# A change to a kernel

A Trainium2 kernel in raw Bass. Each change is traced through the code before it is run; then its result is given, and at the end why.

## The inputs

From the reference program:

~~~python
D_MODEL = 1024
BATCH = 1
SEQ = 256
DEPTH = 1
CHUNK = 64
Q_BLOCK = 128
HEAD_DIM = 64
N_HEADS_A = 8
N_HEADS_B = 8
N_IDX_HEADS = 8
IDX_DIM = 64
MAX_SELECTED_KEYS = 256
ROT_DIM = HEAD_DIM // 4
ROPE_THETA = 500000.0
N_EXPERTS = 32
TOP_K = 4
D_EXPERT = D_MODEL
SWIGLU_LIMIT = 7.0
SWIGLU_ALPHA = 1.702
EXPERT_BLOCK = 256
RMS_EPS = 1e-6
PROJ_WIDTHS = (N_HEADS_A * HEAD_DIM, HEAD_DIM, HEAD_DIM, N_IDX_HEADS * IDX_DIM, IDX_DIM, N_IDX_HEADS, N_HEADS_B * HEAD_DIM, N_HEADS_B * HEAD_DIM, N_HEADS_B * HEAD_DIM, D_MODEL, D_MODEL)
D_PROJ = sum(PROJ_WIDTHS)
kernel_name = 'hybrid_dsa_stickbreak_moe_block'
_drawn_inputs = setup_inputs
def setup_inputs(seed: int = 0) -> dict:
    key = jax.random.key(seed)
    ks = jax.random.split(key, 16)
    def normal(k, shape, scale):
        return jax.random.normal(k, shape, jnp.float32) * scale
    L = DEPTH
    wa = N_HEADS_A * HEAD_DIM
    wb = N_HEADS_B * HEAD_DIM
    return {
        'x': normal(ks[0], (BATCH, SEQ, D_MODEL), 1.0),
        'norm_mix_g': 1.0 + normal(ks[1], (L, D_MODEL), 0.02),
        'w_in': normal(ks[2], (L, D_MODEL, D_PROJ), D_MODEL ** -0.5),
        'q_norm_g': 1.0 + normal(ks[3], (L, HEAD_DIM), 0.02),
        'k_norm_g': 1.0 + normal(ks[4], (L, HEAD_DIM), 0.02),
        'w_proj_a': normal(ks[5], (L, wa, D_MODEL), wa ** -0.5),
        'w_proj_b': normal(ks[6], (L, wb, D_MODEL), wb ** -0.5),
        'w_out': normal(ks[7], (L, D_MODEL, D_MODEL), D_MODEL ** -0.5),
        'norm_ffn_g': 1.0 + normal(ks[8], (L, D_MODEL), 0.02),
        'w_router': normal(ks[9], (L, D_MODEL, N_EXPERTS), D_MODEL ** -0.5),
        'b_router': normal(ks[10], (L, N_EXPERTS), 0.01),
        'w_gate_up': normal(ks[11], (L, N_EXPERTS, D_MODEL, 2 * D_EXPERT), D_MODEL ** -0.5),
        'b_gate_up': normal(ks[12], (L, N_EXPERTS, 2 * D_EXPERT), 0.01),
        'w_down': normal(ks[13], (L, N_EXPERTS, D_EXPERT, D_MODEL), D_EXPERT ** -0.5),
        'b_down': normal(ks[14], (L, N_EXPERTS, D_MODEL), 0.01),
    }
def setup_inputs(seed=0):
    import zlib
    import numpy as np
    out = dict(_drawn_inputs(seed))
    spreads = {}
    factors = {'q_norm_g': 7.078, 'k_norm_g': 5.212, 'b_gate_up': 8.0, 'b_down': 8.0}
    for name, (base, spread) in spreads.items():
        noise = np.random.default_rng([zlib.crc32(name.encode()), seed]).standard_normal(out[name].shape)
        drawn = base * np.exp(spread * noise) if base else spread * noise
        out[name] = jnp.asarray(drawn.astype(out[name].dtype))
    for name, factor in factors.items():
        out[name] = (out[name] * factor).astype(out[name].dtype)
    return out
~~~

## The kernel

This version passes the check below. Parts that the changes do not touch are left out, as marked.

~~~python
from contextlib import ExitStack
import numpy as np
import concourse.bass as bass
from concourse import mybir
F32 = mybir.dt.float32
BF16 = mybir.dt.bfloat16
I32 = mybir.dt.int32
U32 = mybir.dt.uint32
ALU = mybir.AluOpType
ACT = mybir.ActivationFunctionType
AX_X = mybir.AxisListType.X
P = 128
D = 1024
KC = D // P
SEQ = 256
TB = SEQ // P
# ... lines 17 to 24 left out
NE = 32
TOPK = 4
SLOTS = 64
GU, DN = 4, 2
TURNS = GU + DN
PLACES = 12
HALVED = (10, 11)
BREAK = 16
OB = SEQ // SLOTS - 1
# ... lines 34 to 36 left out
ALPHA = 1.702
# ... lines 38 to 44 left out
C_ID, C_SLOT, C_ADM, C_CAUSAL, C_OFF, C_EYE = 0, 128, 256, 768, 1152, 1156
# ... lines 46 to 49 left out
def shape_constants():
# ... lines 51 to 59 left out
    for b in range(TB):
        t = b * P + p
        key = np.arange(SEQ)[None, :]
        c[:, C_ADM + b * SEQ:C_ADM + (b + 1) * SEQ] = np.where(key < (t // CHUNK + 1) * CHUNK, 0.0, NEG)
# ... lines 64 to 67 left out
    ang = np.arange(SEQ, dtype=np.float32)[:, None] * freq[None, :]
# ... lines 69 to 75 left out
    c[:, C_EYE:C_EYE + NE] = (p % NE == np.arange(NE)[None, :]) & (p < 3 * NE)
    return c
def hybrid_block(nc, x, norm_mix_g, w_in, q_norm_g, k_norm_g, w_proj_a, w_proj_b, w_out,
                 norm_ffn_g, w_router, b_router, w_gate_up, b_gate_up, w_down, b_down, consts, out):
    with ExitStack() as ctx:
        def sb(name, shape, dt=F32):
            return ctx.enter_context(nc.sbuf_tensor(name, shape, dt))
        def sem(name):
            return ctx.enter_context(nc.semaphore(name))
# ... lines 85 to 102 left out
        wide_router = once[:, 832:832 + KC * NE + P - NE]
# ... lines 104 to 111 left out
        OBT = sb("OBT", [P, NP2, SEQ])
        bias3 = sb("bias3", [3 * NE, 2 * FF], BF16)
        BG = norm_pair[:, 0:2048]
        WR = wide_router[:, 0:KC * NE].rearrange("p (k e) -> p k e", k=KC)
# ... lines 116 to 134 left out
        gm = hTf = gflat[:, 0:512]
        u1 = tu = actb = gflat[:, 512:1024]
        act_fours = actb.rearrange("p (j h) -> p h j", h=4)
        sg, ysb = gflat[:, 1024:1536], gflat[:, 1536:2048]
        hT = hTf.rearrange("p (c r s) -> p c r s", c=4, r=2)
        ofl = cst[:, C_ADM:C_OFF]
        GT = ofl[:, 0:256]
        OH = ofl[:, 256:384].rearrange("p (b s) -> p b s", b=TB)
        PG = ofl[:, 384:640].rearrange("p (b s) -> p b s", b=TB)
        RK = ofl[:, 640:704].rearrange("p (e b) -> p e b", b=TB)
        GE = ofl[:, 704:768].rearrange("p (e b) -> p e b", b=TB)
        rkc, gtc = ofl[:, 768:770], ofl[:, 770:772]
# ... lines 147 to 152 stand in the diff
        EX = obf[:, 656:720].rearrange("p (b e) -> p b e", b=TB)
        GPAD = obf[:, 720:976].rearrange("p (b e) -> p b e", b=TB)
        AS = sb("AS", [P, TB, NE], BF16)
        before, every = tab[:, 0, :], tab[:, 1, :]
        CNT = sb("CNT", [P, 1], I32)
        SELE = sb("SELE", [3 * NE, SLOTS], BF16)
        ONEB = sb("ONEB", [3 * NE, SLOTS], BF16)
        ident = cst[:, C_ID:C_ID + P]
# ... lines 161 to 164 left out
        adm = cst[:, C_ADM:C_ADM + TB * SEQ].rearrange("p (b s) -> p b s", b=TB)
# ... lines 166 to 170 left out
        eye3 = cst[0:3 * NE, C_EYE:C_EYE + NE]
        Pp = ctx.enter_context(nc.psum_tensor("Pp", [P, 2, 512], F32))
        Ap = ctx.enter_context(nc.psum_tensor("Ap", [P, 4, 512], F32))
        Bp = ctx.enter_context(nc.psum_tensor("Bp", [P, 2, 512], F32))
        Gps, Ups, Yps, Tps = Pp[:, 0, :], Pp[:, 1, :], Bp[:, 0, :], Bp[:, 1, :]
        Rps = Bp[:, 0, 0:3 * NE].rearrange("p (z e) -> p z e", z=3)
        in_c, in_id, in_v, in_b, in_r = (sem(n) for n in ("in_c", "in_id", "in_v", "in_b", "in_r"))
        y_zero, in_bd = sem("y_zero"), sem("in_bd")
        in_x = [sem(f"in_x{b}") for b in range(TB)]
        unit_in = [sem(f"unit_in{u}") for u in range(14)]
        first_lo, first_hi = sem("first_lo"), sem("first_hi")
        place_full = [sem(f"place_full{i}") for i in range(PLACES)]
        gu_used, dn_used = sem("gu_used"), sem("dn_used")
        in_gp, g_pr = sem("in_gp"), sem("g_pr")
        v_chain = sem("v_chain")
        a_chain = sem("a_chain")
        g_chain = sem("g_chain")
        bias_ok, a_bsp, v_bsp = sem("bias_ok"), sem("a_bsp"), sem("v_bsp")
        in_g, p_half, m_gn, a_gn = sem("in_g"), sem("p_half"), sem("m_gn"), sem("a_gn")
        a_sq, v_ms, p_rt, v_xr = sem("a_sq"), sem("v_ms"), sem("p_rt"), sem("v_xr")
        g_tab, g_wr, v_hs = sem("g_tab"), sem("g_wr"), sem("v_hs")
        m_xt, a_xt, v_xt = sem("m_xt"), sem("a_xt"), sem("v_xt")
        m_half, a_half = sem("m_half"), sem("a_half")
        v_roti, v_rota = sem("v_roti"), sem("v_rota")
        m_ti, v_ti, m_ta, v_ta = sem("m_ti"), sem("v_ti"), sem("m_ta"), sem("v_ta")
        m_sc, a_relu, v_sum = sem("m_sc"), sem("a_relu"), sem("v_sum")
        m_lg, v_lg, a_ex, v_pr = sem("m_lg"), sem("v_lg"), sem("a_ex"), sem("v_pr")
        m_pt, v_pt, m_pv, v_pv = sem("m_pt"), sem("v_pt"), sem("m_pv"), sem("v_pv")
        m_bz, a_bl, v_bs = sem("m_bz"), sem("a_bl"), sem("v_bs")
        m_bc, v_ba, a_bp, m_bv, a_bo = sem("m_bc"), sem("v_ba"), sem("a_bp"), sem("m_bv"), sem("a_bo")
        a_sig, m_mg, v_mg, m_wo = sem("a_sig"), sem("m_mg"), sem("v_mg"), sem("m_wo")
        m_lr, v_tk, a_ge, v_as, m_rk, v_rk = (sem(n) for n in ("m_lr", "v_tk", "a_ge", "v_as", "m_rk", "v_rk"))
        m_g, a_g, v_gp = sem("m_g"), sem("a_g"), sem("v_gp")
        m_g0, d_x0, gu_first = sem("m_g0"), sem("d_x0"), sem("gu_first")
        d_oh, m_ga, d_xt, m_gu = sem("d_oh"), sem("m_ga"), sem("d_xt"), sem("m_gu")
        a_xg, m_tx = sem("a_xg"), sem("m_tx")
        d_gm, a_sg, d_act, m_ht, d_ht = sem("d_gm"), sem("a_sg"), sem("d_act"), sem("m_ht"), sem("d_ht")
        d_loc, d_pg = sem("d_loc"), sem("d_pg")
        m_gt, a_gt, m_y, a_y = sem("m_gt"), sem("a_gt"), sem("m_y"), sem("a_y")
        o_full, o_pe, o_dve, o_act, o_loc = (sem(n) for n in ("o_full", "o_pe", "o_dve", "o_act", "o_loc"))
        m_end, v_out, a_out, outs = sem("m_end"), sem("v_out"), sem("a_out"), sem("outs")
# ... lines 212 to 230 left out
        def dn_src(e, s):
            return w_down[0, e, s * 4 * P:(s + 1) * 4 * P, :].rearrange("(p h) n -> p (h n)", h=4)
        def two_slots(i):
            return slot(2 * i, 0, 4096)
# ... lines 235 to 240 stand in the diff
            return sum(by_rows(i) for i in range(e + 1))
        def features(t, k):
            return t[:, (k // 4) * 512:(k // 4 + 1) * 512].rearrange("p (m j h) -> p m h j", m=2, h=2)[:, (k % 4) // 2, k % 2, :]
# ... lines 244 to 250 stand in the diff
        block = ctx.enter_context(nc.Block())
        @block.sync
        def _(sp):
            for b in range(TB):
                sp.dma_start(X[:, b, :], x[0, b * P:(b + 1) * P, :]).then_inc(in_x[b], 16)
            sp.dma_start(ident, consts[:, C_ID:C_ID + P]).then_inc(in_id, 16)
            def load_first_unit():
                dst, src = units[0][0]
                sp.dma_start(dst[:, 0:4, :], src[:, 0:4, :]).then_inc(first_lo, 16)
                sp.dma_start(dst[:, 4:KC, :], src[:, 4:KC, :]).then_inc(first_hi, 16)
            def load_unit(u):
# ... lines 262 to 268 stand in the diff
                if u >= 3:
                    sp.wait_ge(m_half, 4 if u == 3 else 2 if u == 4 else 2 * (u - 1))
                if u:
                    load_unit(u)
# ... lines 273 to 283 left out
                    load_unit(u + 6)
                if u == 4:
                    sp.dma_start(gpair[:, :].rearrange("p (s h) -> p s h", h=2),
                                 norm_ffn_g[0].rearrange("(s p h) -> p s h", p=P, h=2)).then_inc(in_gp, 16)
# ... lines 288 to 294 stand in the diff
                    sp.wait_ge(m_gu, e0 + 1)
                elif i < TURNS - 1:
                    sp.wait_ge(dn_used, e0 * (DN - 1) + i - GU + 1)
# ... lines 298 to 304 stand in the diff
            sp.wait_ge(v_pv, 2)
            sp.wait_ge(a_bo, NP2)
            for turn in range(1, 4):
                load(turn)
            sp.wait_ge(m_mg, KC)
            load(4)
            load(5)
            load(6)
            sp.wait_ge(y_zero, 1)
            for hf in range(2):
                sp.dma_start(ysb[64 * hf:64 * hf + NE, :], b_down[0, :, hf * 512:(hf + 1) * 512]).then_inc(in_bd, 16)
            load(7)
            sp.wait_ge(bias_ok, 2)
            load_half(10, 0)
            load_half(11, 0)
# ... lines 320 to 323 left out
            load_half(10, 1)
            sp.wait_ge(m_rk, TB)
            load_half(11, 1)
            sp.wait_ge(gu_first, 1)
            load_half(PLACES, 0)
            released(PLACES)
            load_half(PLACES, 1)
            for turn in range(PLACES + 1, TURNS * BREAK + PLACES):
                released(turn)
                load(turn)
            sp.wait_ge(v_rk, 1)
            most = sp.value_load(CNT[0:1, 0:1], min_val=0, max_val=SEQ)
            with sp.If(most > SLOTS):
                for turn in range(TURNS * BREAK, TURNS * BREAK + PLACES):
                    sp.wait_ge(place_full[turn % PLACES], full_count(turn))
                with sp.Fori(0, NE) as e:
                    sp.wait_ge(o_pe, e * (6 * OB) + 1)
                    for d in range(GU):
                        sp.dma_start(places[d], gu_src(e, d)).then_inc(o_full, 16)
                    for s in range(DN):
                        sp.dma_start(places[GU + s], dn_src(e, s)).then_inc(o_full, 16)
# ... lines 345 to 353 stand in the diff
            sp.wait_ge(outs, 64)
        @block.gpsimd
        def _(pool):
            nc.gpsimd.memset(mhalf[:, :], -0.5).then_inc(p_half, 1)
# ... lines 358 to 361 left out
            nc.gpsimd.memset(wide_router[:, KC * NE:], 0.0)
# ... lines 363 to 374 left out
            nc.gpsimd.tensor_tensor(WR[:, :, :], WR[:, :, :], g_neg.unsqueeze(2).to_broadcast([P, KC, NE]), ALU.mult)\
# ... lines 376 to 381 left out
        def _(pe):
            mm, tr = nc.tensor.matmul, nc.tensor.transpose
# ... lines 384 to 392 left out
            def token_half(u, b, n):
                if b == 0:
                    pe.wait_ge(unit_in[u], 16 * len(units[u]))
                bank = half_bank()
                for k in range(KC):
                    last = mm(bank[:, 0:n], XT[:, k, b * P:(b + 1) * P], uview(u, n)[:, k, :],
                              start=k == 0, stop=k == KC - 1)
                close_half(last)
            def column_half(u, hf):
                if hf == 0:
                    pe.wait_ge(unit_in[u], 16)
                bank = half_bank()
                for t in range(2):
                    for k in range(KC):
                        c = (2 * hf + t) * P
                        last = mm(bank[:, t * SEQ:(t + 1) * SEQ], uview(u)[:, k, c:c + P], XT[:, k, :],
# ... lines 409 to 412 left out
            tr(Bp[:, 1, 0:2 * KC], gst[:, :], ident[0:2 * KC, 0:2 * KC]).then_inc(m_gn, 1)
            for b in range(TB):
                pe.wait_ge(v_xr, b + 1)
                for i in range(2):
                    for k in range(4 * i, 4 * i + 4):
                        last = tr(Ap[:, 2 * b + i, (k % 4) * P:(k % 4 + 1) * P], XR[:, b, k * P:(k + 1) * P], ident)
                    last.then_inc(m_xt, 1)
            def first_half(b):
                bank = half_bank()
                for k in range(KC):
# ... lines 423 to 430 left out
                    last = mm(bank, XT[:, k, b * P:(b + 1) * P], uview(0)[:, k, :], start=k == 0, stop=k == KC - 1)
# ... lines 432 to 437 left out
            def query_key_transposes(q0, kbank):
                for b in range(TB):
                    for j in range(NP2):
                        tr(Ap[:, q0 + j // 2, (j % 2) * SEQ + b * P:(j % 2) * SEQ + (b + 1) * P],
                           TM[:, b, (QI if q0 == 0 else QA) + j * P:][:, 0:P], ident)
                    last = tr(kbank[:, b * P:(b + 1) * P], KD[:, b, 0:P] if q0 == 0 else KD[:, b, P:2 * P], ident)
                return last
            pe.wait_ge(v_roti, 1)
            query_key_transposes(0, Ap[:, 2, :]).then_inc(m_ti, 1)
            def head_products(qT, kT, b, base, nk):
                for j in range(NP2):
                    for r in range(2):
                        h = slice(64 * r, 64 * r + 64)
                        if nk == SEQ:
                            dst = Ap[:, 2 * r + j // 2, (j % 2) * SEQ:(j % 2 + 1) * SEQ]
                        else:
                            dst = Ap[:, base + r, j * P:(j + 1) * P]
                        last = mm(dst, qT[h, j, b * P:(b + 1) * P], kT[h, 0:nk], start=True, stop=True)
                return last
            def b_logits(p):
                if p >= 1:
                    pe.wait_ge(a_bo, p)
                for r in range(2):
                    h = slice(64 * r, 64 * r + 64)
                    mm(Bp[:, r, 0:SEQ], KBT[h, p, 0:P], QBT[h, p, :], start=True, stop=False, skip_group_check=True)
                for r in range(2):
                    h = slice(64 * r, 64 * r + 64)
                    last = mm(Bp[:, r, SEQ:384], KBT[h, p, P:SEQ], QBT[h, p, P:SEQ], start=False, stop=False,
                              skip_group_check=True)
                last.then_inc(m_bz, 1)
            def b_sums(p):
                pe.wait_ge(v_bs, p + 1)
                for r in range(2):
                    mm(Bp[:, r, 0:384], lneg, SPt[:, r, :], start=False, stop=False, skip_group_check=True)
                    last = mm(Bp[:, r, P:SEQ], oneg, SPt[:, r, SEQ:384], start=False, stop=True,
                              skip_group_check=True)
                last.then_inc(m_bc, 1)
            def b_values(p):
                pe.wait_ge(a_bp, p + 1)
                for r in range(2):
                    c = slice((2 * p + r) * HD, (2 * p + r + 1) * HD)
                    mm(Bp[64 * r:64 * r + 64, 0, 0:SEQ], VBt[:, 0, c], ET[:, r, 0:SEQ], start=True, stop=False,
# ... lines 480 to 506 left out
            head_products(QIT, KIT, 1, 0, SEQ).then_inc(m_sc, 1)
# ... lines 508 to 519 left out
            head_products(QAT, KAT, 1, 0, SEQ).then_inc(m_lg, 1)
# ... lines 521 to 548 left out
            for c in range(KC):
# ... lines 550 to 553 left out
                for ab, (u, o) in enumerate(((10, OAT), (11, OBT))):
                    pe.wait_ge(unit_in[u], 16)
                    for j in range(NP2):
                        last = mm(Pp[:, c % 2, ab * SEQ:(ab + 1) * SEQ], urows(u)[:, j, c * P:(c + 1) * P],
                                  o[:, j, :], start=j == 0, stop=j == NP2 - 1)
                last.then_inc(m_mg, 1)
            def out_projection(b, hf, c0=0, c1=KC):
                for c in range(c0, c1):
                    if b == 0 and hf == 0:
# ... lines 563 to 565 left out
                    last = mm(Ap[:, 2 * b + hf, :], XT[:, c, b * P:(b + 1) * P],
                              urows(12 + c // 4)[:, c % 4, hf * 512:(hf + 1) * 512], start=c == 0, stop=c == KC - 1)
                if c1 == KC:
                    last.then_inc(m_wo, 1)
            def turn_h(b, i):
                pe.wait_ge(v_hs, 2 * b + i + 1)
                bank = Bp[:, i, :] if b == 0 else Ap[:, i, :]
                for k in range(4 * i, 4 * i + 4):
                    last = tr(bank[:, (k % 4) * P:(k % 4 + 1) * P], X[:, b, k * P:(k + 1) * P], ident)
                last.then_inc(m_xt, 1)
            def router_products(b, i):
                pe.wait_ge(a_xt, 9 + 2 * b + i)
                for k in range(4 * i, 4 * i + 4):
                    last = mm(Pp[:, 0, b * P:(b + 1) * P], XT[:, k, b * P:(b + 1) * P],
                              wide_router[:, k * NE:k * NE + P],
# ... lines 581 to 596 left out
            mm(Rps[:, 0, :], before, AS[:, 0, :], start=True, stop=True, skip_group_check=True).then_inc(m_rk, 1)
            router_products(1, 0)
            turn_h(1, 1)
            def gather_first(b, r):
                for k in range(4 * r, 4 * r + 4):
                    last = mm(first_tokens(r)[:, k % 4, :], features(X[:, b, :], k), OH[:, b, :],
                              start=b == 0 and k == 0, stop=b == 1, skip_group_check=True)
                return last
            def biases():
                for q in range(4):
                    mm((Gps, Ups)[q // 2][64 * (q % 2):64 * (q % 2) + 64, :], SELE[:, :],
# ... lines 608 to 611 left out
            mm(Rps[:, 1, :], every, AS[:, 0, :], start=False, stop=False, skip_group_check=True)
            mm(Rps[:, 2, :], every, AS[:, 0, :], start=False, stop=False, skip_group_check=True)
            gather_first(0, 1)
            pe.wait_ge(v_as, 2)
            mm(Rps[:, 1, :], before, AS[:, 1, :], start=False, stop=True, skip_group_check=True)
            mm(Rps[:, 2, :], every, AS[:, 1, :], start=False, stop=True, skip_group_check=True).then_inc(m_rk, 1)
# ... lines 618 to 622 left out
            gather_first(1, 1).then_inc(m_ga, 1)
            def turn_first_gates():
                pe.wait_ge(v_gp, 1)
                for b in range(TB):
                    last = tr(Yps[:, b * P:(b + 1) * P], GPAD[:, b, :], ident)
                last.then_inc(m_g, 1)
            def gather(out_bank):
                for k in range(KC):
                    for b in range(TB):
                        last = mm(out_bank[:, at_slots(k):at_slots(k) + SLOTS], features(X[:, b, :], k), OH[:, b, :],
                                  start=b == 0, stop=b == 1)
                return last
            def gather_rows(out_bank):
                for b in range(TB):
                    for r in range(2):
                        last = mm(out_bank[64 * r:64 * r + 64, :], OH[:, b, :], X[:, b, r * 512:(r + 1) * 512],
                                  start=b == 0, stop=b == 1, skip_group_check=True)
                return last
            def turn_rows(e):
                pe.wait_ge(a_xg, row_gathers(e))
                for c in range(4):
                    last = tr(Tps[:, c * P:(c + 1) * P], features(xg, c), ident)
                last.then_inc(m_tx, 1)
            def gate_up(w, k):
                for q in range(4):
# ... lines 648 to 671 stand in the diff
                pe.wait_ge(place_full[turn % PLACES], full_count(turn))
                return places[turn % PLACES]
            def gather_expert(e):
                pe.wait_ge(d_oh, e + 2)
                if by_rows(e):
                    gather_rows(Tps).then_inc(m_ga, 1)
                else:
                    gather(Tps).then_inc(m_ga, 1)
            def add_h():
                for b in range(TB):
                    for hf in range(2):
                        mm(Ap[:, 2 * b + hf, :], ident, X[:, b, hf * 512:(hf + 1) * 512], start=False, stop=False,
                           skip_group_check=True)
            def scatter_expert(e):
                pe.wait_ge(a_y, e + 1)
                pe.wait_ge(a_gt, e + 1)
                for b in range(TB):
                    scatter(b)
            def overflow():
                with pe.Fori(0, NE) as e:
                    with pe.Fori(0, OB) as j:
                        n = e * OB + j
                        pe.wait_ge(o_dve, n * 5 + 1)
                        gather(Tps).then_inc(o_pe, 1)
                        pe.wait_ge(o_dve, n * 5 + 2)
                        pe.wait_ge(o_full, e * (TURNS * 16) + TURNS * 16)
                        biases()
                        for k in range(KC):
                            last = gate_up(places[k // 2][:, (k % 2) * 2048:(k % 2 + 1) * 2048], k)
                        last.then_inc(o_pe, 1)
                        pe.wait_ge(o_dve, n * 5 + 4)
                        turn_act().then_inc(o_pe, 1)
                        pe.wait_ge(o_dve, n * 5 + 5)
                        for s in range(DN):
                            last = down(places[GU + s], s)
                        last.then_inc(o_pe, 1)
                        turn_gates().then_inc(o_pe, 1)
                        pe.wait_ge(o_act, n * 3 + 3)
                        for b in range(TB):
# ... lines 711 to 717 stand in the diff
                    biases()
                else:
                    pe.wait_ge(d_x0, 1)
                for k in range(KC):
# ... lines 722 to 728 stand in the diff
                    if k == KC - 1:
# ... lines 730 to 735 stand in the diff
                    gather_expert(e + 1)
                if e == 0:
                    pe.wait_ge(a_g, 1)
                    pe.wait_ge(in_bd, 32)
                    for b in range(TB):
                        scatter(b, start=True)
                elif e != BREAK:
                    scatter_expert(e - 1)
                pe.wait_ge(d_act, e + 1)
                turn_act().then_inc(m_ht, 1)
                if e + 1 < NE and by_rows(e + 1):
                    turn_rows(e + 1)
                if e == NE - 6:
                    add_h()
                pe.wait_ge(d_pg, e + 1)
# ... lines 751 to 757 stand in the diff
            scatter_expert(BREAK - 1)
            pe.wait_ge(v_rk, 1)
            most = pe.value_load(CNT[0:1, 0:1], min_val=0, max_val=SEQ)
            with pe.If(most > SLOTS):
# ... lines 762 to 773 stand in the diff
            chain = [0]
            def link(ins):
                chain[0] += 1
                ins.then_inc(v_chain, 1)
# ... lines 778 to 817 left out
            for b in range(TB):
                dve.wait_ge(m_xt, 2 * b + 2)
                V.tensor_tensor(XT[:, 4:KC, b * P:(b + 1) * P], Ap[:, 2 * b + 1, :].rearrange("p (k t) -> p k t", k=4),
# ... lines 821 to 839 left out
            V.tensor_copy(QIT, Ap[:, 0:2, :].rearrange("p a (j t) -> p (a j) t", j=2))
            V.tensor_copy(KIT, Ap[:, 2, 0:SEQ]).then_inc(v_ti, 1)
# ... lines 842 to 881 left out
            def mask_logits(b, nk, src, count):
                dve.wait_ge(m_lg, count)
                L = W1[:, 0:NH * nk].rearrange("p (h s) -> p h s", h=NH)
                link(V.tensor_tensor(L, src, MB[:, b:b + 1, 0:nk].to_broadcast([P, NH, nk]), ALU.add))
# ... lines 886 to 906 left out
            def out_of_bank(sem_, count, dst, src, done):
                dve.wait_ge(sem_, count)
                V.tensor_copy(dst, src).then_inc(done, 1)
            index_scores(1, SEQ, 1)
            dve.wait_ge(m_ta, 1)
            V.tensor_copy(QAT[:, :, :], Ap[:, 2:4, :].rearrange("p a (j t) -> p (a j) t", j=2))
            V.tensor_copy(KAT[:, :], Bp[:, 0, 0:SEQ]).then_inc(v_ta, 1)
            select_keys(1, SEQ)
            index_scores(0, P, 2)
            b_softplus(0)
            mask_logits(1, SEQ, Ap[:, :, :].rearrange("p a (j s) -> p (a j) s", j=2), 1)
# ... lines 918 to 920 left out
            normalise(SEQ, 1)
            b_argument(1)
            out_of_bank(m_pt, 1, W2, Ap[:, :, :].rearrange("p a n -> p (a n)"), v_pt)
            b_softplus(2)
            b_argument(2)
            out_of_bank(m_pv, 1, OAT[:, :, P:SEQ], Ap[:, 0, :].rearrange("p (j q) -> p j q", j=NP2), v_pv)
            mask_logits(0, P, Ap[:, 2:4, :].rearrange("p a (j s) -> p (a j) s", j=NP2), 2)
# ... lines 928 to 930 left out
            out_of_bank(m_pt, 2, W2[:, 0:1024], Ap[:, 0:2, :].rearrange("p a n -> p (a n)"), v_pt)
            out_of_bank(m_pv, 2, OAT[:, :, 0:P], Ap[:, 2, :].rearrange("p (j q) -> p j q", j=NP2), v_pv)
# ... lines 933 to 942 left out
            V.memset(ysb, 0.0).then_inc(y_zero, 1)
            def add_residual(b, hf):
                dve.wait_ge(m_wo, 2 * b + hf + 1)
                h = X[:, b, hf * 512:(hf + 1) * 512]
                V.tensor_tensor(h, h, Ap[:, 2 * b + hf, :], ALU.add).then_inc(v_hs, 1)
                dve.wait_ge(v_hs, 2 * b + hf + 1)
            def sum_squares(b, hf):
                h = X[:, b, hf * 512:(hf + 1) * 512]
                link(V.tensor_tensor_reduce(gm, h, h, 1.0, 0.0, ALU.mult, ALU.add, sm[:, 2 * b + hf:2 * b + hf + 1]))
# ... lines 952 to 956 left out
            def route(b):
                dve.wait_ge(m_lr, b + 1)
                link(V.scalar_tensor_tensor(out=LGT[:, b, :], in0=Pp[:, 0, b * P:b * P + NE], scalar=nrm[:, b:b + 1],
# ... lines 960 to 972 left out
            def gates(b):
# ... lines 974 to 977 left out
                V.tensor_scalar(GPAD[:, b, 0:NE], EX[:, b, :], sm[:, 6 + b:7 + b], None, ALU.mult)
                V.tensor_scalar(GPAD[:, b, 64:64 + NE], EX[:, b, :], sm[:, 6 + b:7 + b], None, ALU.mult)
# ... lines 980 to 1011 left out
            def take_tokens():
                for r in range(2):
                    last = V.tensor_tensor(xT[:, :, r, :], Tps.rearrange("p (c r s) -> p c r s", c=4, r=2)[:, :, r, :],
                                           gpair[:, 4 * r:4 * r + 4].unsqueeze(2).to_broadcast([P, 4, SLOTS]), ALU.mult)
                return last
            def select_expert(e):
                dve.wait_ge(m_ga, e)
                select_slots(RK[:, e, :]).then_inc(d_oh, 1)
            def spread_expert(e):
                if e:
                    dve.wait_ge(m_gt, e)
                spread_gates(RK[:, e, :], GE[:, e, :]).then_inc(d_pg, 1)
            def take_first():
                for r, (taken, done) in enumerate(((m_g0, d_x0), (m_ga, d_xt))):
# ... lines 1026 to 1029 left out
            def take_expert(e):
                if by_rows(e):
                    dve.wait_ge(m_tx, row_gathers(e))
                else:
                    dve.wait_ge(m_ga, e + 1)
# ... lines 1035 to 1041 stand in the diff
                dve.wait_ge(d_loc, e * 2 + 1)
                V.scalar_tensor_tensor(out=tu, in0=u1, scalar=1.0, in1=gm, op0=ALU.add, op1=ALU.mult)\
                    .then_inc(d_loc, 1)
                dve.wait_ge(d_loc, e * 2 + 2)
                dve.wait_ge(a_sg, e + 1)
                V.tensor_tensor(actb, tu, sg, ALU.mult).then_inc(d_act, 1)
            def turned_expert(e):
                dve.wait_ge(m_ht, e + 1)
                V.tensor_copy(hTf, Yps).then_inc(d_ht, 1)
            def overflow():
                dve.wait_ge(m_gt, BREAK)
                with dve.Fori(0, NE) as e:
                    with dve.Fori(0, OB) as j:
# ... lines 1055 to 1066 left out
                        V.tensor_scalar(gm, Gps, LIMIT, None, ALU.min).then_inc(o_dve, 1)
                        V.tensor_scalar(u1, Ups, LIMIT, -LIMIT, ALU.min, ALU.max).then_inc(o_loc, 1)
                        dve.wait_ge(o_loc, n * 3 + 2)
                        V.scalar_tensor_tensor(out=tu, in0=u1, scalar=1.0, in1=gm, op0=ALU.add, op1=ALU.mult)\
# ... lines 1071 to 1073 left out
                        V.tensor_tensor(actb, tu, sg, ALU.mult).then_inc(o_dve, 1)
                        dve.wait_ge(o_pe, n * 6 + 4)
                        V.tensor_copy(hTf, Yps).then_inc(o_dve, 1)
            def expert(e):
                spread_expert(e)
                if e + 1 < NE and e + 1 != BREAK:
                    select_expert(e + 1)
                swiglu_expert(e)
                turned_expert(e)
                if e + 1 < NE and e + 1 != BREAK:
                    take_expert(e + 1)
            dve.wait_ge(g_pr, 1)
            take_first()
            for b in range(TB):
                last = gates(b)
            last.then_inc(v_gp, 1)
            dve.wait_ge(v_gp, 1)
            for e in range(BREAK):
                expert(e)
            dve.wait_ge(v_rk, 1)
            most = dve.value_load(CNT[0:1, 0:1], min_val=0, max_val=SEQ)
            with dve.If(most > SLOTS):
# ... lines 1096 to 1103 stand in the diff
        @block.scalar
        def _(act):
            A = nc.scalar.activation
            nh = [0]
            def evacuate(*parts):
                act.wait_ge(m_half, nh[0] + 1)
                bank = Pp[:, nh[0] % 2, :]
                for i, (dst, a, n, scale) in enumerate(parts):
                    src = bank[:, a:a + n]
                    if len(dst.shape) == 3:
                        src = src.rearrange("p (j t) -> p j t", t=dst.shape[2])
                    ins = A(dst, src, ACT.Copy, scale=scale)
# ... lines 1116 to 1120 left out
            A(XR[:, 1, :], X[:, 1, :], ACT.Square, accum_out=sm[:, 1:2]).then_inc(a_sq, 1)
            act.wait_ge(m_gn, 1)
            A(gains[:, :], Bp[:, 1, 0:2 * KC], ACT.Copy, scale=-0.5).then_inc(a_gn, 1)
            act.wait_ge(a_gn, 1)
            for b in range(TB):
                act.wait_ge(m_xt, 2 * b + 1)
                for k in range(4):
                    A(XT[:, k, b * P:(b + 1) * P], Ap[:, 2 * b, k * P:(k + 1) * P], ACT.Copy,
                      scale=g_mix[:, k:k + 1]).then_inc(a_xt, 1)
# ... lines 1130 to 1134 left out
            A(bias3[:, :], BG[0:3 * NE, :], ACT.Copy).then_inc(a_bsp, 1)
# ... lines 1136 to 1138 left out
            A(bias3[64:96, :], BG[64:96, :], ACT.Copy).then_inc(a_bsp, 1)
            evacuate((TM[:, 0, QA:QA + 512], 0, 512, 1.0))
            A(bias3[32:64, :], BG[32:64, :], ACT.Copy).then_inc(a_bsp, 1)
# ... lines 1142 to 1144 left out
            A(bias3[64:96, :], BG[64:96, :], ACT.Copy).then_inc(bias_ok, 1)
            def relu(b, n, count):
                act.wait_ge(m_sc, count)
                A(W1[:, 0:n], Ap[:, 0:n // 512, :].rearrange("p a n -> p (a n)"), ACT.Relu).then_inc(a_relu, 1)
            def b_log(p):
                act.wait_ge(m_bz, p + 1)
                A(ET, Bp[:, :, 0:384], ACT.Abs).then_inc(a_chain, 1)
                act.wait_ge(a_chain, 2 * p + 1)
                A(ET, ET, ACT.Exp, scale=-1.0).then_inc(a_chain, 1)
                act.wait_ge(a_chain, 2 * p + 2)
                A(ET, ET, ACT.Ln, bias=1.0).then_inc(a_bl, 1)
            def b_exp(p):
                act.wait_ge(v_ba, p + 1)
                A(ET, NT, ACT.Exp).then_inc(a_bp, 1)
            def b_out(p):
                act.wait_ge(m_bv, p + 1)
                A(OBT[:, p, :], Bp[:, 0, 0:SEQ], ACT.Copy).then_inc(a_bo, 1)
            def a_exp(nk, count):
                act.wait_ge(v_lg, count)
                for h in range(NH):
                    A(W1[:, h * nk:(h + 1) * nk], W1[:, h * nk:(h + 1) * nk], ACT.Exp, bias=sm[:, 8 + h:9 + h],
                      accum_out=sm[:, 80 + h:81 + h]).then_inc(a_ex, 1)
            def gate_half(u, hf):
                ab, c = (u - 6) // 2, 4 * ((u - 6) % 2) + 2 * hf
# ... lines 1169 to 1183 left out
            a_exp(SEQ, 1)
# ... lines 1185 to 1201 left out
            for i in range(4):
                gi = G[:, 2 * i:2 * i + 2, :, :].rearrange("p c r t -> p (c r t)")
                A(gi, gi, ACT.Sigmoid).then_inc(a_sig, 1)
            for b in range(TB):
                for i in range(2):
                    act.wait_ge(m_xt, 5 + 2 * b + i)
                    bank = Bp[:, i, :] if b == 0 else Ap[:, i, :]
                    A(XT[:, 4 * i:4 * i + 4, b * P:(b + 1) * P], bank.rearrange("p (k t) -> p k t", k=4), ACT.Copy)\
                        .then_inc(a_xt, 1)
            for b in range(TB):
                act.wait_ge(v_tk, b + 1)
                A(EX[:, b, :], EX[:, b, :], ACT.Exp).then_inc(a_ge, 1)
            act.wait_ge(m_g, 1)
            A(GT, Bp[:, 0, 0:SEQ], ACT.Copy).then_inc(a_g, 1)
            def expert(e):
                act.wait_ge(d_gm, e + 1)
                A(sg, gm, ACT.Sigmoid, scale=ALPHA).then_inc(a_sg, 1)
                if e + 1 < NE and by_rows(e + 1):
                    act.wait_ge(m_ga, e + 2)
                    A(xg, Tps, ACT.Copy).then_inc(a_xg, 1)
                act.wait_ge(m_gt, e + 1)
                A(GT, Gps[:, 0:SEQ], ACT.Copy).then_inc(a_gt, 1)
                act.wait_ge(m_y, e + 1)
                A(ysb, Yps, ACT.Copy).then_inc(a_y, 1)
            def overflow():
                with act.Fori(0, NE) as e:
                    with act.Fori(0, OB) as j:
                        n = e * OB + j
                        act.wait_ge(o_dve, n * 5 + 3)
                        A(sg, gm, ACT.Sigmoid, scale=ALPHA).then_inc(o_act, 1)
                        act.wait_ge(o_pe, n * 6 + 5)
                        A(ysb, Yps, ACT.Copy).then_inc(o_act, 1)
                        act.wait_ge(o_pe, n * 6 + 6)
                        A(GT, Gps[:, 0:SEQ], ACT.Copy).then_inc(o_act, 1)
            for e in range(BREAK):
                expert(e)
            act.wait_ge(v_rk, 1)
# ... lines 1239 to 1246 stand in the diff
                act.wait_ge(a_out, b + 1)
                act.dma_start(out[0, b * P:(b + 1) * P, 512:D], X[:, b, 512:D]).then_inc(outs, 16)
_INS = ["x", "norm_mix_g", "w_in", "q_norm_g", "k_norm_g", "w_proj_a", "w_proj_b", "w_out", "norm_ffn_g",
        "w_router", "b_router", "w_gate_up", "b_gate_up", "w_down", "b_down"]
def kernel(**inputs):
# ... lines 1252 to 1259 left out
    args.append(nc.dram_tensor("out_h", (1, SEQ, D), F32, kind="ExternalOutput").ap())
# ... lines 1261 to 1263 left out
~~~

## The check

Each version is built for the chip and then run in the instruction-level simulator with its race detector on. The run must end, and the outputs must be finite and agree with the reference within bounds. A version can fail by a data race, a semaphore race, a deadlock, NaN or inf, wrong values, a read of memory that it has not written, or a refusal by the build. The simulator fills memory that was never written with NaN and refuses most reads of bytes that still belong to an earlier tile.

## Change 1, to the kernel above

~~~diff
--- before.py
+++ after.py
@@ -147,6 +147,8 @@
         obf = OBT[:, :, :].rearrange("p j t -> p (j t)")
         xTf, xg = obf[:, 0:512], obf[:, 512:1024]
         xT = xTf.rearrange("p (c r s) -> p c r s", c=4, r=2)
+        gm_last, GT_last = xg, sg[:, 0:SEQ]
+        hT_last = gm_last.rearrange("p (c r s) -> p c r s", c=4, r=2)
         LGT = obf[:, 512:576].rearrange("p (b e) -> p b e", b=TB)
         M8 = obf[:, 576:592].rearrange("p (b k) -> p b k", b=TB)
         MRK = obf[:, 592:656].rearrange("p (b e) -> p b e", b=TB)
@@ -235,6 +237,11 @@
         places = [more[:, :, :].rearrange("p a n -> p (a n)"), two_slots(4), two_slots(5), two_slots(3),
                   att_pair[:, 0:4096], unit[:, 1, :], two_slots(0), unit[:, 0, :], two_slots(1), two_slots(2),
                   norm_pair[:, :], gate_rest[:, 2048:6144]]
+        use = [(e, i) for e in range(NE - 2) for i in range(TURNS)]
+        use += [(e, i) for e in (NE - 2, NE - 1) for i in range(GU)]
+        use += [(e, i) for e in (NE - 2, NE - 1) for i in range(GU, TURNS)]
+        turn_of = {piece: turn for turn, piece in enumerate(use)}
+        LAST = TURNS * NE - 1
         def by_rows(e):
             return e != 0 and e != BREAK
         def row_gathers(e):
@@ -244,7 +251,7 @@
         def first_tokens(r):
             return (Tps[:, 0:256], Yps[:, 256:512])[r].rearrange("p (c s) -> p c s", c=4)
         def full_count(turn):
-            halves = turn % PLACES in HALVED or (turn % PLACES == 0 and turn >= PLACES)
+            halves = (turn % PLACES in HALVED) + (turn % PLACES == 0 and turn >= PLACES) + (turn == LAST)
             return 16 * (turn // PLACES + 1 + halves)
         def at_slots(k):
             return ((k % 4) * 2 + k // 4) * SLOTS
@@ -262,7 +269,7 @@
                 for dst, src in units[u]:
                     sp.dma_start(dst, src).then_inc(unit_in[u], 16)
             def load(turn, full=None):
-                e, i = divmod(turn, TURNS)
+                e, i = use[turn]
                 src = gu_src(e, i) if i < GU else dn_src(e, i - GU)
                 sp.dma_start(places[turn % PLACES], src).then_inc(full or place_full[turn % PLACES], 16)
             for u in range(11):
@@ -288,7 +295,7 @@
                 if u == 9:
                     load(0)
             def released(turn):
-                e0, i = divmod(turn - PLACES, TURNS)
+                e0, i = use[turn - PLACES]
                 if i < GU - 1:
                     sp.wait_ge(gu_used, e0 * (GU - 1) + i + 1)
                 elif i == GU - 1:
@@ -298,7 +305,7 @@
                 else:
                     sp.wait_ge(m_y, e0 + 1)
             def load_half(turn, h):
-                e, i = divmod(turn, TURNS)
+                e, i = use[turn]
                 src = gu_src(e, i) if i < GU else dn_src(e, i - GU)
                 part = slice(2048 * h, 2048 * h + 2048)
                 sp.dma_start(places[turn % PLACES][:, part], src[:, part]).then_inc(place_full[turn % PLACES], 16)
@@ -345,9 +352,12 @@
                 sp.wait_ge(o_pe, NE * 6 * OB + 1)
                 for turn in range(TURNS * BREAK, TURNS * BREAK + PLACES):
                     load(turn, full=o_full)
-            for turn in range(TURNS * BREAK + PLACES, TURNS * NE):
+            for turn in range(TURNS * BREAK + PLACES, LAST):
                 released(turn)
                 load(turn)
+            released(LAST)
+            for h in range(2):
+                load_half(LAST, h)
             for b in range(TB):
                 sp.wait_ge(v_out, b + 1)
                 sp.dma_start(out[0, b * P:(b + 1) * P, 0:512], X[:, b, 0:512]).then_inc(outs, 16)
@@ -648,24 +658,24 @@
                     last = mm((Gps, Ups)[q // 2][64 * (q % 2):64 * (q % 2) + 64, :], xT[:, k % 4, k // 4, :],
                               w[:, q * 512:(q + 1) * 512], start=False, stop=k == KC - 1, skip_group_check=True)
                 return last
-            def turn_act():
+            def turn_act(bank=Yps):
                 for c in range(4):
-                    last = tr(Yps[:, c * P:(c + 1) * P], act_fours[:, c, :], ident)
+                    last = tr(bank[:, c * P:(c + 1) * P], act_fours[:, c, :], ident)
                 return last
-            def down(w, s):
-                for c in range(4):
+            def down(w, s, bank=Yps, turned=hT, c0=0, c1=4):
+                for c in range(c0, c1):
                     for hf in range(2):
-                        last = mm(Yps[64 * hf:64 * hf + 64, :], hT[:, c, s, :],
+                        last = mm(bank[64 * hf:64 * hf + 64, :], turned[:, c, s, :],
                                   w[:, c * 1024 + hf * 512:][:, 0:512], start=s == 0 and c == 0,
                                   stop=s == DN - 1 and c == 3, skip_group_check=True)
                 return last
             def turn_gates():
                 tr(Gps[:, 0:P], PG[:, 0, :], ident)
                 return tr(Gps[:, P:SEQ], PG[:, 1, :], ident)
-            def scatter(b, start=False, stop=False):
+            def scatter(b, start=False, stop=False, gates=GT):
                 for hf in range(2):
                     h = slice(64 * hf, 64 * hf + 64)
-                    last = mm(Ap[:, 2 * b + hf, :], GT[h, b * P:(b + 1) * P], ysb[h, :],
+                    last = mm(Ap[:, 2 * b + hf, :], gates[h, b * P:(b + 1) * P], ysb[h, :],
                               start=start, stop=stop, skip_group_check=True)
                 return last
             def piece(turn):
@@ -711,7 +721,7 @@
                             last = scatter(b)
                         last.then_inc(o_pe, 1)
                 pe.wait_ge(o_full, 16 * (NE * TURNS + PLACES))
-            def expert(e):
+            def gate_up_expert(e):
                 if e:
                     pe.wait_ge(d_xt, e + 1)
                     pe.wait_ge(a_gt, e)
@@ -722,7 +732,7 @@
                     if e == 0 and k == 4:
                         pe.wait_ge(d_xt, 1)
                     if k % 2 == 0:
-                        w = piece(TURNS * e + k // 2)
+                        w = piece(turn_of[e, k // 2])
                     last = gate_up(w[:, (k % 2) * 2048:(k % 2 + 1) * 2048], k)
                     if e == 0 and k == 0:
                         last.then_inc(gu_first, 1)
@@ -730,6 +740,8 @@
                         last.then_inc(m_gu, 1)
                     elif k % 2:
                         last.then_inc(gu_used, 1)
+            def expert(e):
+                gate_up_expert(e)
                 if e == 0:
                     turn_first_gates()
                 if e + 1 < NE and e + 1 != BREAK:
@@ -751,7 +763,7 @@
                 turn_gates().then_inc(m_gt, 1)
                 pe.wait_ge(d_ht, e + 1)
                 for s in range(DN):
-                    last = down(piece(TURNS * e + GU + s), s)
+                    last = down(piece(turn_of[e, GU + s]), s)
                     last.then_inc(m_y if s == DN - 1 else dn_used, 1)
             for e in range(BREAK):
                 expert(e)
@@ -762,12 +774,40 @@
                 pe.sem_inc(o_pe, 1)
                 overflow()
             gather_expert(BREAK)
-            for e in range(BREAK, NE):
+            def last_experts():
+                e, n = NE - 2, NE - 1
+                gate_up_expert(e)
+                gather_expert(n)
+                scatter_expert(e - 1)
+                pe.wait_ge(d_gm, e + 1)
+                pe.wait_ge(d_pg, e + 1)
+                turn_gates().then_inc(m_gt, 1)
+                turn_rows(n)
+                pe.wait_ge(d_act, e + 1)
+                turn_act().then_inc(m_ht, 1)
+                gate_up_expert(n)
+                pe.wait_ge(d_ht, e + 1)
+                down(piece(turn_of[e, GU]), 0).then_inc(dn_used, 1)
+                pe.wait_ge(d_pg, n + 1)
+                turn_gates().then_inc(m_gt, 1)
+                pe.wait_ge(d_act, n + 1)
+                turn_act(Tps).then_inc(m_ht, 1)
+                down(piece(turn_of[e, GU + 1]), 1).then_inc(m_y, 1)
+                pe.wait_ge(d_ht, n + 1)
+                down(piece(turn_of[n, GU]), 0, Ups, hT_last).then_inc(dn_used, 1)
+                scatter_expert(e)
+                w = places[LAST % PLACES]
+                for h in range(2):
+                    pe.wait_ge(place_full[LAST % PLACES], full_count(LAST) - 16 * (1 - h))
+                    last = down(w, 1, Ups, hT_last, 2 * h, 2 * h + 2)
+                last.then_inc(m_y, 1)
+                pe.wait_ge(a_y, NE)
+                pe.wait_ge(a_gt, NE)
+                for b in range(TB):
+                    scatter(b, stop=True, gates=GT_last).then_inc(m_end, 1)
+            for e in range(BREAK, NE - 2):
                 expert(e)
-            pe.wait_ge(a_y, NE)
-            pe.wait_ge(a_gt, NE)
-            for b in range(TB):
-                scatter(b, stop=True).then_inc(m_end, 1)
+            last_experts()
         @block.vector
         def _(dve):
             V = nc.vector
@@ -1035,7 +1075,7 @@
                 if e:
                     V.tensor_scalar(SELE[:, :], ONEB[:, :], eye3[:, e:e + 1], None, ALU.mult)
                 take_tokens().then_inc(d_xt, 1)
-            def swiglu_expert(e):
+            def swiglu_expert(e, gm=gm):
                 dve.wait_ge(m_gu, e + 1)
                 V.tensor_scalar(gm, Gps, LIMIT, None, ALU.min).then_inc(d_gm, 1)
                 V.tensor_scalar(u1, Ups, LIMIT, -LIMIT, ALU.min, ALU.max).then_inc(d_loc, 1)
@@ -1096,8 +1136,17 @@
                 overflow()
             select_expert(BREAK)
             take_expert(BREAK)
-            for e in range(BREAK, NE):
+            for e in range(BREAK, NE - 2):
                 expert(e)
+            spread_expert(NE - 2)
+            select_expert(NE - 1)
+            swiglu_expert(NE - 2)
+            take_expert(NE - 1)
+            turned_expert(NE - 2)
+            spread_expert(NE - 1)
+            swiglu_expert(NE - 1, gm_last)
+            dve.wait_ge(m_ht, NE)
+            V.tensor_copy(gm_last, Tps).then_inc(d_ht, 1)
             for b in range(TB):
                 dve.wait_ge(m_end, b + 1)
                 V.tensor_copy(X[:, b, 0:512], Ap[:, 2 * b, :]).then_inc(v_out, 1)
@@ -1239,8 +1288,26 @@
             most = act.value_load(CNT[0:1, 0:1], min_val=0, max_val=SEQ)
             with act.If(most > SLOTS):
                 overflow()
-            for e in range(BREAK, NE):
+            def last_experts():
+                e, n = NE - 2, NE - 1
+                act.wait_ge(d_gm, e + 1)
+                A(sg, gm, ACT.Sigmoid, scale=ALPHA).then_inc(a_sg, 1)
+                act.wait_ge(m_ga, n + 1)
+                A(xg, Tps, ACT.Copy).then_inc(a_xg, 1)
+                act.wait_ge(m_gt, e + 1)
+                A(GT, Gps[:, 0:SEQ], ACT.Copy).then_inc(a_gt, 1)
+                act.wait_ge(d_gm, n + 1)
+                A(sg, gm_last, ACT.Sigmoid, scale=ALPHA).then_inc(a_sg, 1)
+                act.wait_ge(m_gt, n + 1)
+                act.wait_ge(d_act, n + 1)
+                A(GT_last, Gps[:, 0:SEQ], ACT.Copy).then_inc(a_gt, 1)
+                act.wait_ge(m_y, e + 1)
+                A(ysb, Yps, ACT.Copy).then_inc(a_y, 1)
+                act.wait_ge(m_y, n + 1)
+                A(ysb, Ups, ACT.Copy).then_inc(a_y, 1)
+            for e in range(BREAK, NE - 2):
                 expert(e)
+            last_experts()
             for b in range(TB):
                 act.wait_ge(m_end, b + 1)
                 A(X[:, b, 512:D], Ap[:, 2 * b + 1, :], ACT.Copy).then_inc(a_out, 1)
~~~

### Trace

1. Hunks in order.
 - Names: `gm_last` = `xg` (obf 512:1024), `GT_last` = `sg[:, 0:SEQ]`, `hT_last` is a view of `gm_last`.
 - `use`, `turn_of`, `LAST` = 191: the piece order of experts 30 and 31.
 - `full_count`: one more half count for `LAST`.
 - `load`, `released`, `load_half`: index through `use`.
 - SP tail: turn 191 goes as two halves on `place_full[11]`.
 - PE helpers: `bank`, `turned`, `c0`, `c1`, `gates` parameters.
 - PE `expert` is split; pieces go by `turn_of`; new `last_experts` uses Gps, Ups, Yps, Tps.
 - DVE: `swiglu_expert` takes `gm`; new tail order for experts 30 and 31.
 - ACT: new `last_experts`.

2. Turn order. `use` has 30*6 = 180 regular entries, then 180..183 = (30,0..3), 184..187 = (31,0..3), 188,189 = (30,4),(30,5), 190,191 = (31,4),(31,5). PE consumes gate-up 30, gate-up 31, down(30,0), down(30,1), down(31,0), down(31,1), the same order. Does `released` look at a reordered piece? Turn 191 looks at `use[179]` = (29,5), so `m_y` >= 30; turn 180 looks at (28,0), `gu_used` >= 85. All released pieces belong to experts up to 29 and keep their old formulas. Closed.

3. `full_count`. Turn 24: 16*(2+1+1) = 64; place 0 received 16, 32 and 16. Turn 23 in place 11: 16*(1+1+1) = 48, from 32 and 16. Turn 191: 16*(15+1+1+1) = 288; place 11 received 32 for turn 11, fourteen single loads (224), then 32, which is 288. The totals are right.

4. Half wait for `LAST`. SP issues `load_half(LAST, 0)` and `load_half(LAST, 1)` back to back, both on `place_full[11]`, from 256. PE waits `full_count(LAST) - 16 * (1 - h)`, so 272 for h = 0 and 288 for h = 1. Can 272 be met by a mix of the two? The Trainium skill's page "DMA: Bandwidth & Descriptors" says that two DMAs in flight sharing one semaphore can fill each other's count, since the engines finish independently. Nothing between the two issues waits. So the 272 wait can be met by increments of the second half: a semaphore-race hazard. By contrast `first_lo` and `first_hi` are separate. This stays open as a fault; its place in time is weighed below.

5. Expert 30 on PE. `gate_up_expert(30)` waits `d_xt` 31 and `a_gt` 30. `gather_expert(31)` waits `d_oh` 33, raised by DVE's `select_expert(31)`, which waits only `m_ga` 31 and follows `spread_expert(30)` (`m_gt` 30). `scatter_expert(29)` waits `a_y` 30 and `a_gt` 30. Then PE waits `d_gm` 31 and `d_pg` 31 and calls `turn_gates()` into Gps. `d_gm` 31 comes from the instruction that reads Gps for `gm`, so that overwrite is ordered. Ups is another bank, and DVE may still read it. Closed by `pe.wait_ge(d_gm, e + 1)`.

6. `turn_rows(31)` waits `a_xg`; ACT writes `xg` after `d_gm` 31 and `m_ga` 32. It overwrites Tps only after `xg` was copied. DVE's `take_expert(31)` follows `swiglu_expert(30)`, so xT and SELE are no longer read by gate-up 30 (`m_gu` 31). `turn_act()` writes Yps after `d_act` 31; Yps was drained at `a_y` 30. No cycle: DVE's `swiglu_expert(30)` needs `a_sg` 31, and ACT raises it at once after `d_gm` 31.

7. `gate_up_expert(31)` waits `d_xt` 32 and `a_gt` 31. Biases overwrite Gps and Ups: ACT's read of Gps is covered by `a_gt` 31, DVE's Ups read of expert 30 by `d_xt` 32. Closed. `m_gu` reaches 32 on the last product.

8. DVE after that: `turned_expert(30)` (`m_ht` 31, `d_ht` 31), `spread_expert(31)` (`m_gt` 31, raises `d_pg` to 32), then `swiglu_expert(31, gm_last)`, which waits `m_gu` 32 and runs `V.tensor_scalar(gm, Gps, LIMIT, None, ALU.min).then_inc(d_gm, 1)`, raising `d_gm` to 32. Note that `d_pg` 32 is raised before this read of Gps.

9. PE after `m_gu` 32: `pe.wait_ge(d_ht, e + 1)` (31), `down(piece(turn_of[e, GU]), 0)` into Yps with a wait on `place_full[8]`, `pe.wait_ge(d_pg, n + 1)` (32), `turn_gates().then_inc(m_gt, 1)`. `turn_gates` writes `Gps[:, 0:P]` and `Gps[:, P:SEQ]`. What orders it after the DVE read of Gps in step 8? `d_ht` 31 precedes that read on DVE. `d_pg` 32 precedes it too. `place_full[8]` comes from a DMA released by `gu_used`/`m_gu` of expert 29. No wait on `d_gm` 32 stands here, and `pe.wait_ge(d_act, n + 1)`, which would cover it, comes after `turn_gates`. The regular `expert(e)` waits `d_act` e+1 before `turn_gates`; the call for expert 30 waits `d_gm`.

10. So PE transposes into Gps columns 0..255, all partitions, unordered with the DVE read of Gps columns 0..511. DVE can also be late: after `m_gu` 32 it may still owe nothing but the read, while PE is delayed only by eight matmuls of down(30,0). The usual timing may let the read win, but no semaphore enforces it. The page "PSUM — Partial Sum Buffer" also makes a TensorE write beside a VectorE read in the same bank and quadrant a collision. This is a data race on the expert's gate bank, independent of the router's choice.

11. Remaining reuse. `gm_last` over `xg`: turn_rows(31) read it before `m_gu` 32. ACT's `sg` for 31 overwrites after `d_gm` 32, which follows `d_act` 31. `GT_last` over `sg` waits `d_act` 32. `turn_act(Tps)` follows `d_act` 32, so `take_expert(31)` has read Tps. `V.tensor_copy(gm_last, Tps)` follows the DVE use of `gm_last` and `a_sg` 32. Down of 31 into Ups waits `d_ht` 32, after the DVE Ups read. `scatter_expert(30)` waits `a_y` 31 and `a_gt` 31; ACT's second `ysb` write waits `m_y` 32, raised after that scatter on PE. All closed.

12. Deadlock check: ACT waits `m_gt` 32 and `d_act` 32, then `m_y` 31. PE raises `m_gt` 32 without needing ACT beyond `a_gt` 31, and needs `d_act` 32, for which `a_sg` 32 was already given. Then `m_y` 31, `d_ht` 32, and `a_y` 31. No cycle. Operands are legal: ACT reads PSUM and writes SBUF, PE writes PSUM.

13. Ranking. Two faults: the unordered Gps overwrite at the gate transposes of expert 31, and the 272 wait on `place_full[11]`. The Gps one is reached earlier in PE program order, on every schedule unordered. The shared-semaphore half wait comes several waits later, and how strictly two DMAs of one queue are treated is less sure. The forecast is a data race on Gps, with a semaphore race as the nearest alternative.

Verdict before the run: it fails with a data race (chance of passing: 6 in 100).

### Result

The version failed with a data race.

~~~text
PsumBankConflict: PSUM bank conflict (core 0): PE WRITE(Pp) and the earlier DVE READ(Pp) both use PSUM bank 0, partitions 0-31, and nothing orders them: the earlier instruction is DVE instruction #586 and engine PE is only synchronized with DVE instructions through #585.
Prior Instruction I-5253 : DVE TensorScalarPtr wait:S[m_gu]>=32 out=[dt.float32@OBT_set+512:[[1024, 128], [1, 512]]] in=[dt.float32@Pp_set:[[1024, 128], [1, 512]], 7] op0=AluOpType.min reverse0=False op1=AluOpType.bypass reverse1=False apply_transpose=False is_tensor_scalar_addr=False is_scalar_tensor_tensor=False is_tensor_tensor_scan=False negate_second_output=False  update:S[d_gm]++1
Current Instruction I-4079 :  PE Matmult wait:S[d_pg]>=32 out=[dt.float32@Pp_set:[[1024, 128], [1, 128]]] in=[dt.float32@cst_set:[[1188, 128], [1, 128]], dt.float32@cst_set+640:[[1188, 128], [1, 128]]] start_tensor_calc=True stop_tensor_calc=True is_transpose=True tile_size=(128, 128) tile_position=(0, 0) 
~~~

## Trying a fix

Steps 9 and 10 found this: DVE #586 is expert 31's `Gps` read raising `d_gm` to 32, while PE's transpose knows #585 through `d_pg` 32. PE needs `d_gm` 32 before that write. Step 4's 272 wait is a second fault; its later half needs its own semaphore.

~~~diff
--- before.py
+++ after.py
@@ -182,4 +182,5 @@
         unit_in = [sem(f"unit_in{u}") for u in range(14)]
         first_lo, first_hi = sem("first_lo"), sem("first_hi")
+        last_hi = sem("last_hi")
         place_full = [sem(f"place_full{i}") for i in range(PLACES)]
         gu_used, dn_used = sem("gu_used"), sem("dn_used")
@@ -252,5 +253,5 @@
             return (Tps[:, 0:256], Yps[:, 256:512])[r].rearrange("p (c s) -> p c s", c=4)
         def full_count(turn):
-            halves = (turn % PLACES in HALVED) + (turn % PLACES == 0 and turn >= PLACES) + (turn == LAST)
+            halves = (turn % PLACES in HALVED) + (turn % PLACES == 0 and turn >= PLACES)
             return 16 * (turn // PLACES + 1 + halves)
         def at_slots(k):
@@ -305,9 +306,10 @@
                 else:
                     sp.wait_ge(m_y, e0 + 1)
-            def load_half(turn, h):
+            def load_half(turn, h, full=None):
                 e, i = use[turn]
                 src = gu_src(e, i) if i < GU else dn_src(e, i - GU)
                 part = slice(2048 * h, 2048 * h + 2048)
-                sp.dma_start(places[turn % PLACES][:, part], src[:, part]).then_inc(place_full[turn % PLACES], 16)
+                sp.dma_start(places[turn % PLACES][:, part], src[:, part])\
+                    .then_inc(full or place_full[turn % PLACES], 16)
             sp.wait_ge(v_pv, 2)
             sp.wait_ge(a_bo, NP2)
@@ -357,6 +359,6 @@
                 load(turn)
             released(LAST)
-            for h in range(2):
-                load_half(LAST, h)
+            load_half(LAST, 0)
+            load_half(LAST, 1, full=last_hi)
             for b in range(TB):
                 sp.wait_ge(v_out, b + 1)
@@ -790,4 +792,5 @@
                 down(piece(turn_of[e, GU]), 0).then_inc(dn_used, 1)
                 pe.wait_ge(d_pg, n + 1)
+                pe.wait_ge(d_gm, n + 1)
                 turn_gates().then_inc(m_gt, 1)
                 pe.wait_ge(d_act, n + 1)
@@ -799,5 +802,5 @@
                 w = places[LAST % PLACES]
                 for h in range(2):
-                    pe.wait_ge(place_full[LAST % PLACES], full_count(LAST) - 16 * (1 - h))
+                    pe.wait_ge(last_hi if h else place_full[LAST % PLACES], 16 if h else full_count(LAST))
                     last = down(w, 1, Ups, hT_last, 2 * h, 2 * h + 2)
                 last.then_inc(m_y, 1)
~~~

`d_gm` 32 completes the DVE read before `turn_gates` writes `Gps`, and DVE raises it needing only `m_gu` 32, so no cycle arises. Place 11 now ends at 272, which `full_count(LAST)` gives, and `last_hi` ends at 16. The risks are a miscounted wait, one more semaphore, and another fault in the reordered tail; the recounted reuse of `ysb`, `sg` and `xg` holds, so passing is likely. Chance of passing: 88 in 100.

The patched version passed the check.

The run confirms that this version passes, though it was not run on a chip. The `d_gm` wait cures the fault and gives up only the unsafe overlap with that read. The failing run stopped before the 272 wait, so `last_hi` is argued, not proven alone. "needing only `m_gu` 32" is too narrow: DVE first passes `m_ht` 31 and `m_gt` 31, both raised earlier by PE, so no cycle arises.

## Why change 1 failed

A wait covers a read only if its count is raised by that read or by something ordered after it. The ordinary `expert(e)` has `pe.wait_ge(d_act, e + 1)` before `turn_gates()`, and expert 30's call has its own `d_gm` wait.

The Trainium skill's page "PSUM — Partial Sum Buffer" says that the chip does not arbitrate: it raises `PSUM_COLLISION`, and the reader mostly gets wrong data. A chip is exposed when the two accesses overlap, and also when a transpose lands before the read has taken its columns, since the read then returns the transposed gates.

The trace in hindsight. Steps 9 and 10 decided it, naming the exact pair and the missing `d_gm` 32.

One slip, in step 9: "released by `gu_used`/`m_gu` of expert 29". Turn 188 looks at `use[176]` = (29,2), so its own wait is `gu_used` >= 90; `m_gu` 30 belongs to turn 189. The finding is unaffected.

Step 4's finding holds by the rule: the second half's increments are ordered neither after the 272 wait nor after the first half's increments. Whether the check objects to the shared count was not run. The patched version's pass agrees with the closures in steps 5 to 8, 11 and 12.

To carry over. When a software pipeline reorders a loop body, check each PSUM overwrite against every other engine's access to the bank, and ask whether the count waited on is raised by that access or by something ordered after it, or only by an earlier instruction of the same engine.
